# A change to a kernel

A Trainium2 kernel in raw Bass. Each change is traced through the code before it is run; then its result is given, and at the end why.

## The inputs

From the reference program:

~~~python
D_MODEL = 1024
BATCH = 1
SEQ = 256
DEPTH = 2
N_MEM = 256
HEAD_DIM = 64
SWA_HEADS = 8
SWA_KV_HEADS = 2
SWA_GROUP = SWA_HEADS // SWA_KV_HEADS
WINDOW = 128
SB_HEADS = 8
SB_BLOCK = 128
HGRN_HEAD_DIM = 128
HGRN_HEADS = D_MODEL // HGRN_HEAD_DIM
HGRN_CHUNK = 32
XA_HEADS = 4
XA_HEAD_DIM = D_MODEL // XA_HEADS
D_FF = 128 * ((8 * D_MODEL // 3 + 127) // 128)
CONV_WIDTH = 3
ROPE_THETA = 10000.0
EPS = 1e-6
N_EVEN = (DEPTH + 1) // 2
N_ODD = DEPTH // 2
SWA_Q_W = SWA_HEADS * HEAD_DIM
SWA_KV_W = SWA_KV_HEADS * HEAD_DIM
SB_W = SB_HEADS * HEAD_DIM
AB_IN = SWA_Q_W + 2 * SWA_KV_W + 3 * SB_W
AB_OUT = SWA_Q_W + SB_W
N_MIXERS = 2
POOL_WINDOWS = (2, 4, 8, 16)
POOL_GROUPS = len(POOL_WINDOWS)
POOL_GROUP_DIM = D_MODEL // POOL_GROUPS
N_HEADS = 16
N_KV_GROUPS = 4
HEADS_PER_GROUP = N_HEADS // N_KV_GROUPS
HEAD_DIM_2 = D_MODEL // N_HEADS
Q_DIM = N_HEADS * HEAD_DIM_2
KV_DIM = N_KV_GROUPS * HEAD_DIM_2
N_BRANCHES = 3
CMP_STRIDE = 16
CMP_BLOCK = 2 * CMP_STRIDE
def setup_inputs(seed=0):
    out = dict(first_inputs(seed))
    for name, value in second_inputs(seed + 1).items():
        if name != "x":
            out[name + "_2"] = value
    return out
def setup_inputs(seed=0):
    import zlib
    import numpy as np
    out = dict(_drawn_inputs(seed))
    spreads = {}
    factors = {'norm_cross': 8.0,
     'norm_mem': 5.31,
     'swa_q_norm': 5.954,
     'swa_k_norm': 7.579,
     'hgrn_o_norm': 3.441,
     'xa_q_norm': 8.0,
     'xa_k_norm': 7.681,
     'nsa_pe_k_2': 23.017,
     'nsa_pe_v_2': 3.737,
     'swa_sinks': 8.0}
    for name, (base, spread) in spreads.items():
        noise = np.random.default_rng([zlib.crc32(name.encode()), seed]).standard_normal(out[name].shape)
        drawn = base * np.exp(spread * noise) if base else spread * noise
        out[name] = __import__('jax').numpy.asarray(drawn.astype(out[name].dtype))
    for name, factor in factors.items():
        out[name] = (out[name] * factor).astype(out[name].dtype)
    return out
~~~

## The kernel

This version passes the check below. Parts that the changes do not touch are left out, as marked.

~~~python
from contextlib import ExitStack
import concourse.bass as bass
import numpy as np
from concourse import mybir
F32 = mybir.dt.float32
F32R = mybir.dt.float32r
I32 = mybir.dt.int32
U32 = mybir.dt.uint32
ALU = mybir.AluOpType
ACT = mybir.ActivationFunctionType
AX = mybir.AxisListType.X
P = 128
T = 256
D = 1024
NB = D // P
BLK = T
SLOT = 16 * P
QUARTERS = 4
BANKS = 3
RAWS = 6
DEPTH = 4
FF = 22
MOE_FF = 28
EXPERTS = 8
HALF = MOE_FF // 2
ALPHA = 4.0 ** 0.25
NCMP = 15
# ... lines 28 to 41 left out
    for layer in range(2):
# ... lines 43 to 61 left out
PHASES, PER_EXPERT, SLOTS = plan()
# ... lines 63 to 66 left out
CONST = {}
# ... lines 68 to 84 left out
def build(nc, stream, x_in, mem_in, pos_in, params, consts, stage_consts, w1_in, out):
    ctx = ExitStack()
    with ctx:
# ... lines 88 to 90 left out
        def sb(name, cols, dt=F32):
            at = used[0]
            used[0] = at + (cols * 4 + 31) // 32 * 32
            t = nc.alloc_sbuf_tensor_at(name, [P, cols], dt, offset=at)
            placed[name] = at
            return t
        def over(name, first, cols, dt=F32, skip=0):
            return nc.alloc_sbuf_tensor_at(name, [P, cols], dt, offset=placed[first] + skip * 4)
        def sem(name):
            return ctx.enter_context(nc.semaphore(name))
        raw = [sb(f"raw{i}", SLOT) for i in range(RAWS)]
# ... lines 102 to 111 stand in the diff
        par = sb("par", N_PARAM)
        stage = sb("stage", 1024)
        zero = sb("zero", P, F32R)
        small = sb("small", 640)
# ... lines 116 to 131 stand in the diff
            at, size = CONST[name]
            return const[:, at + a:at + (size if n is None else a + n)]
        def R(name, a=0, n=1):
            return par[:, PARAM[name][0] + a:PARAM[name][0] + a + n]
        def W(block, n=1):
            return work[:, block * BLK:(block + n) * BLK]
        def Wc(col, n):
            return work[:, col:col + n]
# ... lines 140 to 143 left out
        def r3(ap, b):
            return ap.rearrange("p (b c) -> p b c", b=b)
        raw_loaded = [sem(f"raw_loaded{i}") for i in range(RAWS)]
        hi_ready = sem("hi_ready")
        lo_ready = [sem(f"lo_ready{i}") for i in range(RAWS)]
        slot_used = sem("slot_used")
        banks_drained = sem("banks_drained")
        gate_act = sem("gate_act")
        act_ready = sem("act_ready")
# ... lines 153 to 174 left out
        rstd_ready = sem("rstd_ready")
# ... lines 176 to 180 left out
        h_ready = sem("h_ready")
# ... lines 182 to 305 left out
        SWA_U, XA_U, NSA_U = 0, (4, 6), 8
# ... lines 307 to 315 left out
        CMP_LANE = 66
        CMP_COLS = (20 * BLK, 24 * BLK)
# ... lines 318 to 353 left out
        def xa_bank(pair):
            return 4 + 2 * pair
        def mem_hi(c):
            return alo[:, c * BLK:(c + 1) * BLK]
        def mem_lo(c):
            return alo[:, (8 + c) * BLK:(9 + c) * BLK] if c < 6 else ahi[:, (2 + c) * BLK:(3 + c) * BLK]
# ... lines 360 to 369 left out
        def breaking_drained(u):
            return 2 * u + 2
        def o_bank(kind, o):
# ... lines 373 to 379 stand in the diff
            return (g % BANKS, (g + 1) % BANKS) if pair == 0 else ((g + 2) % BANKS, 3)
        def value_source(g):
            for name, (source, step) in VALUE_SOURCES.items():
# ... lines 383 to 389 left out
        def source_of(g):
# ... lines 391 to 395 left out
            for layer in range(2):
                s = g - PHASES[f"kv{layer}"].g
# ... lines 398 to 405 left out
        def wait_lo(eng, g, e=0):
            eng.wait_ge(lo_ready[g % RAWS], e * (PER_EXPERT // RAWS) + (g // RAWS + 1))
# ... lines 408 to 411 left out
        def _(sp):
# ... lines 413 to 419 left out
            sp.dma_start(Wc(10752, 256).bitcast(I32), pos_in).then_inc(positions_loaded, 16)
            for k in range(2, RAWS):
                sp.dma_start(raw[k][:, :], stream[source_of(k)]).then_inc(raw_loaded[k], 16)
            def load(g, source):
                sp.wait_ge(slot_used, g + (1 - RAWS))
                sp.dma_start(raw[g % RAWS][:, :], stream[source]).then_inc(raw_loaded[g % RAWS], 16)
# ... lines 426 to 428 left out
            def load_values(g, source, step, half):
                sp.wait_ge(slot_used, g + (1 - RAWS))
                two = stream[source:source + 2 * step].rearrange("(two s) p (b h x) -> p b two s h x", s=step, b=2, h=2)[:, :, :, 0, half]
                sp.dma_start(raw[g % RAWS][:, :].rearrange("p (b two x) -> p b two x", two=2, b=2), two).then_inc(raw_loaded[g % RAWS], 16)
# ... lines 433 to 438 left out
            with sp.Fori(0, EXPERTS) as e:
                for g in range(FIRST, FIRST + PER_EXPERT):
                    sp.wait_ge(slot_used, e * PER_EXPERT + (g + 1 - RAWS))
                    at, half = expert_slot(g)
                    to = raw[g % RAWS]
                    if half is None:
                        sp.dma_start(to[:, :], stream[e * PER_EXPERT + at]).then_inc(raw_loaded[g % RAWS], 16)
                    else:
                        two = stream[bass.ds(e * PER_EXPERT + at, 2)].rearrange("two p (b h x) -> p b two h x", b=2, h=2)
                        sp.dma_start(to[:, :].rearrange("p (b two x) -> p b two x", b=2, two=2), two[:, :, :, half]).then_inc(
# ... lines 449 to 456 left out
        def _(pool):
            def split_lo(g, e=0, odd=0):
                pool.wait_ge(hi_ready, e * PER_EXPERT + (g + 1))
                nc.gpsimd.tensor_tensor(wlo[g % RAWS][:, :], raw[g % RAWS][:, :], whi[hi_at(g, odd)][:, :].bitcast(F32),
                                        ALU.subtract).then_inc(lo_ready[g % RAWS], 1)
# ... lines 462 to 474 left out
        def _(act):
            chain = [0]
            def link(ins):
                chain[0] += 1
                ins.then_inc(act_step, 1)
                act.wait_ge(act_step, chain[0])
            def split_hi(g, e=0, odd=0):
                act.wait_ge(raw_loaded[g % RAWS], e * (16 * PER_EXPERT // RAWS) + 16 * (g // RAWS + 1))
                if g >= DEPTH:
                    act.wait_ge(slot_used, e * PER_EXPERT + (g - DEPTH + 1))
                nc.scalar.activation(whi[hi_at(g, odd)][:, :], raw[g % RAWS][:, :], ACT.Copy).then_inc(hi_ready, 1)
# ... lines 486 to 493 left out
            def norm_act(n, count, eps):
                act.wait_ge(sums_ready, n + 1)
                link(nc.scalar.activation(rstd[:, :], ps[:, 7, 0:BLK], ACT.Ln, scale=1.0 / count, bias=eps_ap(eps)))
                nc.scalar.activation(rstd[:, :], rstd[:, :], ACT.Exp, scale=-0.5).then_inc(rstd_ready, 1)
            def round_quarter(c, src):
                nc.scalar.activation(hh[:, c * 512:(c + 1) * 512], src[:, c * 512:(c + 1) * 512], ACT.Copy).then_inc(hi_done, 1)
# ... lines 500 to 539 left out
            def softmax_act(kind, u0, between=None):
                if between is not None:
                    between[-1]()
                us = units(kind)
                for step in range(len(us) + 2):
# ... lines 545 to 547 left out
                    if step >= 2:
                        u = u0 + step - 2
                        nk = P * key_tiles(kind, us[step - 2][1])
                        act.wait_ge(pt_ready, u + 1)
                        at_least(act, pv_done, u - 1)
                        nc.scalar.activation(r3(PT[u % 2], 4)[:, :, 0:nk], r3(banks(2), 4)[:, :, 0:nk], ACT.Copy).then_inc(pt_copied, 1)
                    if between is not None and step in between:
# ... lines 555 to 561 stand in the diff
                        for s in range(ph.n):
                            if before_last is not None and i == 3 and s == ph.n - 1:
                                before_last()
# ... lines 565 to 584 stand in the diff
                act.dma_start(W(24, 8), mem_in).then_inc(mem_loaded, 16)
                def mem_squares():
                    act.wait_ge(mem_loaded, 16 * (layer + 1))
# ... lines 588 to 591 left out
                def key_squares():
                    act.wait_ge(banks_drained, kv.e + 4)
# ... lines 594 to 599 left out
                def keep_last_values():
                    act.wait_ge(slot_used, kv.g + 12)
                    act.wait_ge(banks_drained, kv.e + 10)
                    nc.scalar.activation(W(26, 2), ps[:, value_banks(f"kv{layer}", 1)[0], :], ACT.Copy).then_inc(banks_drained, 1)
                def keep_turned(pair):
                    u = u0 + pair
                    act.wait_ge(pt_ready, u + 1)
                    nc.scalar.activation(PT[u % 2], banks(xa_bank(pair)), ACT.Copy).then_inc(pt_copied, 1)
# ... lines 608 to 664 left out
            xa_act(0, "ab_out")
            rms_act(3)
            def hg_input():
# ... lines 668 to 674 stand in the diff
            act.wait_ge(hg_lb, 1)
            nc.scalar.activation(small[:, 416:432], small[:, 400:416], ACT.Exp).then_inc(hg_lb_exp, 1)
            hg = PHASES["hg_in"]
# ... lines 678 to 699 left out
            for s in range(hg.n):
                if s in (9, 11):
                    pair = s // 2 - 4
                    act.wait_ge(slot_used, hg.g + s + 1)
# ... lines 704 to 719 left out
                if s == 9:
                    act.wait_ge(hg_s, 3)
                    nc.scalar.activation(HG_A[:, :, 1, :], r3(banks(4), 8), ACT.Copy).then_inc(hg_a, 1)
# ... lines 723 to 725 left out
            nc.scalar.activation(W(24, 8), W(24, 8), ACT.Silu).then_inc(hg_gate, 1)
# ... lines 727 to 752 left out
            out_rstd(3)
            out_round(2)
            out_round(3)
# ... lines 756 to 762 stand in the diff
                                     ACT.Copy).then_inc(pool_first, 1)
            for g in range(QUARTERS):
                act.wait_ge(pool_mixed, g + 1)
                round_quarter(g, hf)
                nc.scalar.activation(x[:, g * 512:(g + 1) * 512], x[:, g * 512:(g + 1) * 512], ACT.Copy, scale=ALPHA).then_inc(pool_scaled, 1)
            split_phase("pool")
# ... lines 769 to 775 stand in the diff
                nc.scalar.activation(small[:, 64:160], ps[:, 7, 0:96], ACT.Sigmoid).then_inc(gates_ready, 1)
            def cmp_hidden_silu():
                act.wait_ge(cmp_bias, 1)
                hidden = [ps[:, 7, 128 + 128 * br:192 + 128 * br].rearrange("p (g n) -> p g n", g=4)[:, :, 0:NCMP] for br in range(2)]
                nc.scalar.activation(small[:, 160:220].rearrange("p (g n) -> p g n", g=4), hidden[0], ACT.Silu, bias=small[:, 280:281])
                nc.scalar.activation(CMP_V.rearrange("p (g n) -> p g n", g=4)[:, :, 0:NCMP], hidden[1], ACT.Silu,
# ... lines 782 to 798 left out
            def few_keep_hi(e, q):
                act.wait_ge(few_turned, e * HALF + (q + 1))
                nc.scalar.activation(few_act(ahi, q), ps[:, 7, 0:2 * P], ACT.Copy).then_inc(few_act_hi, 1)
            def few_keep_y(e):
                act.wait_ge(slot_used, e * PER_EXPERT + (FIRST + PER_EXPERT))
# ... lines 804 to 808 left out
            def few_expert(e):
                for part in range(2):
                    gu, down = PHASES[f"moe_gu{part}"], PHASES[f"moe_down{part}"]
                    for s in range(gu.n):
# ... lines 813 to 816 left out
                        if s % 2:
                            act.wait_ge(slot_used, e * PER_EXPERT + (gu.g + s + 1))
                            act.wait_ge(few_tok, e * HALF + (q + 1))
                            nc.scalar.activation(few_gate(q), ps[:, q % 2, 0:2 * P], ACT.Silu).then_inc(gate_act, 1)
# ... lines 821 to 836 left out
            with act.Else():
                def expert(e, odd):
                    for part in range(2):
                        gu, down = PHASES[f"moe_gu{part}"], PHASES[f"moe_down{part}"]
                        for s in range(gu.n):
                            bank = pair_bank(part * HALF + s)
                            act.wait_ge(slot_used, e * PER_EXPERT + (gu.g + (s | 1) + 1))
                            act.wait_ge(act_ready, e * (2 * HALF) + (gu.a + s - 2))
                            nc.scalar.activation(Wc(512 * ((part * HALF + s) % 4), BLK), ps[:, bank, 0:BLK], ACT.Silu).then_inc(gate_act, 1)
# ... lines 846 to 852 left out
        def _(pe):
# ... lines 854 to 862 left out
            def keep_warm(bank, n):
                for _ in range(n):
                    mm(ps[:, bank, 0:BLK], zero[:, :], zero[:, :].unsqueeze(1).to_broadcast([P, 2, P]), start=True, stop=True)
            def proj_slot(ph, s, e=0, h=None, odd=0, idle=0, norm=None, first=0, src=None):
                g, bank = ph.g + s, (ph.g + s) % BANKS
                hi, lo = whi[hi_at(g, odd)], wlo[g % RAWS]
                wait_lo(pe, g, e)
                if ph.e + s > 2:
                    pe.wait_ge(banks_drained, e * (2 * HALF) + (ph.e + s - 2))
                if norm is not None:
                    keep_warm(bank, 6)
                    pe.wait_ge(rstd_ready, norm + 1)
                keep_warm(bank, idle)
                waits = h is not None and s == first
                by_rows = [(b, c) for b in range(2) for c in range(NB)]
                for b, c in sorted(by_rows, key=lambda bc: bc[1]) if waits else by_rows:
                    if waits and b == 0 and c % 2 == 0:
                        pe.wait_ge(h_ready, QUARTERS * (h - 1) + c // 2 + 1)
                    w = slice((b * NB + c) * P, (b * NB + c + 1) * P)
                    x_hi, x_lo = (t[:, c * BLK:(c + 1) * BLK] for t in (hh, hl)) if src is None else src(c)
# ... lines 883 to 888 stand in the diff
                hi, lo = whi[hi_at(g)], wlo[g % RAWS]
                wait_lo(pe, g)
                if half == 0:
                    pe.wait_ge(banks_drained, ph.e + s - (2 if pair else 1))
                by_in = lambda t, c: t[:, :].rearrange("p (b two c n) -> p c b two n", b=2, two=2, c=NB // 2)[:, c]
                for tt in range(2):
                    to = ps[:, value_banks(name, pair)[tt], :].rearrange("p (two b n) -> p b two n", two=2, b=2)
                    for c in range(NB // 2):
                        n = half * (NB // 2) + c
                        x_hi, x_lo = (t[:, n * BLK:(n + 1) * BLK] for t in (hh, hl)) if src is None else src(n)
                        tokens = slice(tt * P, (tt + 1) * P)
                        last = split_x(to, x_hi[:, tokens], x_lo[:, tokens], by_in(hi, c), by_in(lo, c),
                                       start=half == 0 and c == 0, stop=half == 1 and c == NB // 2 - 1)
                last.then_inc(slot_used, 1)
            def proj_pe(name, h, then=None, idle=0, norm=None):
# ... lines 904 to 911 left out
            def down_slot(ph, s, a0, e=0, odd=0):
                g = ph.g + s
                hi, lo = whi[hi_at(g, odd)], wlo[g % RAWS]
                wait_lo(pe, g, e)
                for c in range(2):
                    m = slice((2 * s + c) * BLK, (2 * s + c + 1) * BLK)
                    pe.wait_ge(act_ready, e * (2 * HALF) + (a0 + 2 * s + c + 1))
                    for b in range(NB):
                        w = slice((c * NB + b) * P, (c * NB + b + 1) * P)
                        last = split_mm(ps[:, 3 + b // 2, (b % 2) * BLK:(b % 2 + 1) * BLK], hi[:, w], lo[:, w], ahi[:, m], alo[:, m],
                                        False, False, skip_group_check=True)
                last.then_inc(slot_used, 1)
            def down_last(ph, s, a0):
                g = ph.g + s
                hi, lo = whi[hi_at(g)], wlo[g % RAWS]
                wait_lo(pe, g)
                pe.wait_ge(act_ready, a0 + 2 * s + 2)
                for b in range(NB):
# ... lines 930 to 934 left out
                    if b % 2:
                        last.then_inc(acc_ready if b < NB - 1 else slot_used, 1)
            def acc_zero(start, stop):
                for b in range(4):
                    last = mm(ps[:, 3 + b, :], zero[:, :], zero[:, :].unsqueeze(1).to_broadcast([P, 4, P]), start=start, stop=stop,
                              skip_group_check=True)
                return last
            def sums_pe(src, bank, wait):
# ... lines 943 to 969 left out
            def layer_norm_pe(i, mean, idle):
                mean()
                keep_warm(7, idle)
                norm_pe(8 + i)
            def ffn_pe(layer, h, norm, idle):
                at_least(pe, acc_drained, QUARTERS * layer)
                for i in range(4):
                    ph = PHASES[f"ffn{layer}_{i}"]
# ... lines 978 to 984 stand in the diff
                            acc_zero(True, False)
                        for s in range(ph.n):
                            if i == 3 and s == ph.n - 1:
# ... lines 988 to 990 left out
            def turn(dst, src):
                return nc.tensor.transpose(dst, src, ident)
            def softmax_pe(kind, u0, o0, q_at, k_at, v_at, cmp=None, between=None):
                us = units(kind)
                branches = 2 if kind == "nsa" else 1
                for step in range(len(us) + 4):
# ... lines 997 to 1027 left out
                    if step >= 4:
# ... lines 1029 to 1045 left out
                        for h in range(4):
                            at = 2 * place(kind, h)
                            for kt in range(kts):
                                last = mm(out_at(h), v_at(g, h, kt, br), pt[:, (at + kt) * P:(at + kt + 1) * P],
                                          start=(h < 2 and kt == 0 and br == 0 and cmp is None), stop=(kt == kts - 1 and br == branches - 1),
                                          skip_group_check=True)
                        last.then_inc(pv_done, 1)
            def xa_pe(layer, h):
                kv, u0 = PHASES[f"kv{layer}"], XA_U[layer]
                mem = lambda c: (mem_hi(c), mem_lo(c))
# ... lines 1056 to 1060 left out
                def scores(pair):
                    pe.wait_ge(heads_ready, 2 + 2 * layer + pair)
# ... lines 1063 to 1068 left out
                def turn_probs(pair):
                    u = u0 + pair
                    pe.wait_ge(probs_ready, u + 1)
                    for n in range(8):
                        last = turn(ps[:, xa_bank(pair) + n // 4, (n % 4) * P:(n % 4 + 1) * P], PROBS[u % 3][:, n * P:(n + 1) * P])
                    last.then_inc(pt_ready, 1)
                def products(pair):
                    u = u0 + pair
                    pe.wait_ge(pt_copied, u + 1)
                    pe.wait_ge(banks_drained, kv.e + 10 + 2 * pair)
                    for hl_ in range(2):
                        for qt in range(2):
                            for eb in range(2):
                                b, n = 2 * hl_ + eb, 2 * (2 * hl_ + qt)
                                for kt in range(2):
                                    last = mm(ps[:, xa_bank(pair) + b // 2, (b % 2) * 256 + qt * P:(b % 2) * 256 + (qt + 1) * P],
                                              Wc(6144 + kt * 1024 + (2 * (2 * pair + hl_) + eb) * P, P),
# ... lines 1086 to 1097 stand in the diff
                        pe.wait_ge(key_squares_folded, layer + 1)
                        head_sums_of(W(32, 8), range(4), 4)
                    if s == 6:
# ... lines 1101 to 1124 left out
            def token_rstd():
                pe.wait_ge(rstd_ready, 1)
# ... lines 1127 to 1197 left out
            def hg_rstd_columns():
                pe.wait_ge(rstd_ready, 5)
# ... lines 1200 to 1258 left out
            hi, lo = whi[hi_at(ph.g)], wlo[ph.g % RAWS]
# ... lines 1260 to 1296 left out
            def hidden_layers():
# ... lines 1298 to 1300 left out
                for br in range(2):
                    for j in range(16):
                        at = CMP_COLS[br] + j % 8 * CMP_LANE + j // 8
# ... lines 1304 to 1315 left out
            def compressed_scores():
# ... lines 1317 to 1319 left out
                for qt in range(2):
                    for h in range(16):
                        g, rows = h // 4, slice(64 * (h % 2), 64 * (h % 2) + 64)
                        at = (qt * 8 + h // 2 % 2 * 4 + g) * NCMP
# ... lines 1324 to 1378 left out
            def few_gather(pair, r, bank):
                takes = few_r[:, FEW_TAKE + pair * 512:FEW_TAKE + (pair + 1) * 512].rearrange("p (e t n) -> p t e n", e=2, t=2)
                for c in range(4):
                    n = 4 * r + c
                    to = ps[:, bank + c // 2, (c % 2) * 256:(c % 2 + 1) * 256].rearrange("p (e n) -> p e n", e=2)
# ... lines 1384 to 1399 left out
            def few_gu(gu, s, e, q):
# ... lines 1401 to 1405 left out
                for c in range(NB // 2):
                    n = e % 2 * NB + s % 2 * 4 + c
                    at = slice(n * P, (n + 1) * P)
# ... lines 1409 to 1417 left out
            def few_down(down, s, e, q, opens, closes):
                g = down.g + s
                hi, lo = whi[hi_at(g, e % 2)], wlo[g % RAWS]
# ... lines 1421 to 1429 left out
            def few_spread(e, r, bank):
                give = few_r[:, FEW_GIVE + e * 256:FEW_GIVE + (e + 1) * 256]
                for c in range(4):
                    n = 4 * r + c
                    to = ps[:, bank + c // 2, (c % 2) * 256:(c % 2 + 1) * 256]
# ... lines 1435 to 1483 left out
            with pe.Else():
# ... lines 1485 to 1492 left out
                def many_gu(gu, s, e, odd, j):
                    g, k = gu.g + s, s % 2
                    hi, lo = whi[hi_at(g, odd)], wlo[g % RAWS]
                    wait_lo(pe, g, e)
                    if k == 0:
                        pe.wait_ge(banks_drained, e * (2 * HALF) + (gu.e + s - 2))
                        for i in range(2):
                            mm(ps[:, pair_bank(j + i), :], zero[:, :], zero[:, :].unsqueeze(1).to_broadcast([P, 4, P]), start=True, stop=False,
                               skip_group_check=True)
# ... lines 1502 to 1521 left out
        def _(dve):
            chain, order = [0], [dve_step]
            V = nc.vector
            def step(ins):
                chain[0] = chain[0] + 1
                ins.then_inc(order[0], 1)
            def sync():
                dve.wait_ge(order[0], chain[0])
            def link(ins):
                step(ins)
                sync()
# ... lines 1533 to 1536 left out
            def drain(ph, s, write):
                dve.wait_ge(slot_used, ph.g + s + 1)
                write((ph.g + s) % BANKS, s).then_inc(banks_drained, 1)
# ... lines 1540 to 1653 left out
            def maxima(kind, u, g, scores):
# ... lines 1655 to 1663 left out
                V.tensor_tensor(small[:, s0 + 8:s0 + 12], small[:, s0:s0 + 4], R("sinks", 4 * g, 4), ALU.add).then_inc(negmax_ready, 1)
            def normalise(kind, u, g, qt, br):
# ... lines 1666 to 1670 left out
                if kind == "nsa":
                    at = 64 + qt * 48 + g * 12
# ... lines 1673 to 1697 left out
            def sliding_kept(u):
# ... lines 1699 to 1702 left out
                if u % 2:
                    dve.wait_ge(o_drained, sliding_drained(u))
                    V.memset(small[:, 639:640], 0.0).then_inc(h_ready, 1 if u == 1 else 2)
                if u == 3:
                    dve.wait_ge(o_drained, breaking_drained(u))
                    V.memset(small[:, 638:639], 0.0).then_inc(h_ready, 1)
            def evacuate(blocks, col, outputs, width=P):
                b0, n = blocks
                view = lambda t: t[:, :].rearrange("p (b c) -> p b c", b=NB)[:, b0:b0 + n, col:col + width]
                src = outputs[:, 0:n * width].rearrange("p (b c) -> p b c", b=n)
                link(V.tensor_copy(view(hh), src))
                V.tensor_tensor(view(hl), src, view(hh).bitcast(F32), ALU.subtract).then_inc(o_drained, 1)
            def conv_ffn(layer, l, alpha, after=None):
                conv = l is not None
                for i in range(4):
# ... lines 1718 to 1722 left out
                    first = 0 if i == 0 else HALF
                    for s in range(ph.n):
                        bank = (ph.g + s) % BANKS
                        buf = Wc(512 * bank, 512)
                        f = Wc(1536 + 256 * bank, 256)
                        dve.wait_ge(slot_used, ph.g + s + 1)
                        if conv:
                            for b in range(2):
                                p0 = b * FF + first + s
                                step(V.tensor_scalar(buf[:, b * BLK:(b + 1) * BLK], ps[:, bank, b * BLK:(b + 1) * BLK],
                                                     R("conv_w", l * 132 + 88 + p0), R("conv_b", l * 44 + p0), ALU.mult, ALU.add))
                            sync()
                            for tap in (1, 2):
                                for b in range(2):
                                    p0 = b * FF + first + s
                                    o = buf[:, b * BLK + tap:(b + 1) * BLK]
                                    ins = V.scalar_tensor_tensor(out=o, in0=ps[:, bank, b * BLK:(b + 1) * BLK - tap],
                                                                 scalar=R("conv_w", l * 132 + (2 - tap) * 44 + p0), in1=o,
                                                                 op0=ALU.mult, op1=ALU.add)
# ... lines 1742 to 1745 left out
                            ins.then_inc(banks_drained, 1)
                            split_lo(ph.g + s + AHEAD)
                            dve.wait_ge(banks_drained, ph.e + s + 1)
# ... lines 1749 to 1758 stand in the diff
                        dve.wait_ge(acc_ready, (QUARTERS - 1) * layer + c + 1)
                    else:
                        dve.wait_ge(slot_used, ph.g + ph.n)
                    if after is not None and c == QUARTERS - 1:
                        after(0)
                    V.scalar_tensor_tensor(out=xs(c), in0=xs(c), scalar=alpha, in1=ps[:, 3 + c, :], op0=ALU.mult,
                                           op1=ALU.add).then_inc(acc_drained, 1)
                    if not conv and c in (1, 2):
# ... lines 1767 to 1771 left out
                if after is not None:
# ... lines 1773 to 1775 left out
            def split_act(s, f):
                at = slice(s * BLK, (s + 1) * BLK)
                link(V.tensor_copy(ahi[:, at], f))
                V.tensor_tensor(alo[:, at], f, ahi[:, at].bitcast(F32), ALU.subtract).then_inc(act_ready, 1)
            def xa(layer, before):
                mem, kv, u0 = W(24, 8), PHASES[f"kv{layer}"], XA_U[layer]
                out = PHASES[before]
                def mem_halves():
                    mem_to_hi = lambda c: step(V.tensor_copy(alo[:, c * 512:(c + 1) * 512], q4(mem, c)))
                    lo_at = lambda c: alo[:, 2048 + c * 512:2560 + c * 512] if c < 3 else ahi[:, 2048:2560]
                    mem_to_lo = lambda c: V.tensor_tensor(lo_at(c), q4(mem, c), alo[:, c * 512:(c + 1) * 512].bitcast(F32),
                                                          ALU.subtract).then_inc(h_ready, 1)
                    sync()
                    staged(mem_to_hi, mem_to_lo)
                def mem_norm():
                    dve.wait_ge(rstd_ready, layer * 4 + 2)
# ... lines 1792 to 1794 left out
                for s in range(out.n):
# ... lines 1796 to 1798 left out
                    drain(out, s, lambda bank, s: V.scalar_tensor_tensor(out=xs(s), in0=xs(s), scalar=1.0, in1=ps[:, bank, :],
                                                                         op0=ALU.mult, op1=ALU.add))
# ... lines 1801 to 1807 left out
                def scale_heads(heads, blk, gain, r, after):
                    dve.wait_ge(xa_rstd, 3 * layer + after)
                    for h in heads:
                        for c in range(2):
                            ins = V.scalar_tensor_tensor(out=W(blk + 2 * h + c), in0=W(blk + 2 * h + c), scalar=R(gain, 2 * layer + c),
                                                         in1=W(r + h), op0=ALU.mult, op1=ALU.mult)
# ... lines 1814 to 1820 stand in the diff
                for s in range(12):
                    if s == 8:
                        maxima("xa", u0, 0, r3(banks(xa_bank(0)), 4))
                    if s == 10:
                        maxima("xa", u0 + 1, 0, r3(banks(xa_bank(1)), 4))
                    split_lo(kv.g + s + AHEAD)
                    if s == 4:
                        dve.wait_ge(xa_key_squares, layer + 1)
                        heads = W(32, 8).rearrange("p (n b c) -> p n b c", n=4, b=2)
                        V.tensor_tensor(heads[:, :, 0], heads[:, :, 0], heads[:, :, 1], ALU.add).then_inc(key_squares_folded, 1)
# ... lines 1831 to 1849 left out
                    if 4 <= s < 8:
                        if s == 4:
                            dve.wait_ge(h_ready, QUARTERS * (4 + 6 * layer))
                        dve.wait_ge(banks_drained, kv.e + s + 1)
                        link(V.tensor_tensor(q4(hf, s - 4), W(16 + 2 * (s - 4), 2), W(16 + 2 * (s - 4), 2), ALU.mult))
                        fold_into(512 * (s - 4), 512 * (s - 4) + BLK, BLK).then_inc(xa_squares, 1)
                for pair in range(2):
                    dve.wait_ge(pv_done, u0 + pair + 1)
                    evacuate((4 * pair, 4), 0, banks(xa_bank(pair)), BLK)
                    dve.wait_ge(o_drained, XA_O[layer] + pair + 1)
                    V.memset(small[:, 638 + pair:639 + pair], 0.0).then_inc(h_ready, 2)
                proj_add(f"o{layer}", square=4 * layer + 3)
            def attention_whole(outputs):
                dve.wait_ge(o_drained, outputs)
                V.memset(small[:, 639:640], 0.0).then_inc(h_ready, QUARTERS)
# ... lines 1865 to 1962 left out
            b, q, key = W(8, 8), W(0, 8), W(32, 8)
# ... lines 1964 to 1999 left out
            def keep(k):
# ... lines 2001 to 2003 left out
                at = 0 if lv == "diag" else lv
# ... lines 2005 to 2252 left out
            with dve.If(few_flag(dve)):
# ... lines 2254 to 2268 left out
                def keep_gathered(pair, r):
                    dve.wait_ge(gathered_ps, 2 * pair + r + 1)
                    kept = [keep_x_hi(r, odd, 5) for odd in range(2)]
                    for odd in range(2):
                        lo = keep_x_lo(r, odd, 5, kept[odd])
# ... lines 2274 to 2282 left out
                for odd in range(2):
                    if odd == 0:
                        dve.wait_ge(gathered_ps, 1)
                    first = keep_x_hi(0, odd, 5)
# ... lines 2287 to 2397 left out
def _constants():
# ... lines 2399 to 2402 left out
    first = (i % 64) < 32
# ... lines 2404 to 2434 left out
    for layer in range(2):
# ... lines 2436 to 2480 left out
~~~

## The check

Each version is built for the chip and then run in the instruction-level simulator with its race detector on. The run must end, and the outputs must be finite and agree with the reference within bounds. A version can fail by a data race, a semaphore race, a deadlock, NaN or inf, wrong values, a read of memory that it has not written, or a refusal by the build. The simulator fills memory that was never written with NaN and refuses most reads of bytes that still belong to an earlier tile.

## Change 1, to the kernel above

~~~diff
--- before.py
+++ after.py
@@ -102,10 +102,10 @@
         wlo = [over(f"wlo{i}", f"raw{i}", SLOT, F32R) for i in range(RAWS)]
         whi = [sb(f"whi{i}", SLOT, F32R) for i in range(DEPTH)]
         x = sb("x", NB * BLK)
-        hh = sb("hh", NB * BLK, F32R)
-        hl = sb("hl", NB * BLK, F32R)
-        ahi = sb("ahi", HALF * BLK, F32R)
-        alo = sb("alo", HALF * BLK, F32R)
+        h_pair = sb("h_pair", 2 * NB * BLK, F32R)
+        hh, hl = h_pair[:, 0:NB * BLK], h_pair[:, NB * BLK:]
+        a_pair = sb("a_pair", 2 * HALF * BLK, F32R)
+        ahi, alo = a_pair[:, 0:HALF * BLK], a_pair[:, HALF * BLK:]
         hf = sb("hf", NB * BLK)
         rstd = sb("rstd", BLK)
         const = sb("const", N_CONST)
@@ -116,16 +116,16 @@
         idx = sb("idx", 16, U32)
         few = sb("few", 1, I32)
         work = sb("work", 52 * BLK)
-        probs_t = over("probs_t", "ahi", 2048)
-        hg_values = over("hg_values", "ahi", 2048)
-        hg_d0 = over("hg_d0", "ahi", 2048, skip=2048)
-        hg_d1 = over("hg_d1", "ahi", 2048, skip=4096)
+        probs_t = over("probs_t", "a_pair", 2048)
+        hg_values = over("hg_values", "a_pair", 2048)
+        hg_d0 = over("hg_d0", "a_pair", 2048, skip=2048)
+        hg_d1 = over("hg_d1", "a_pair", 2048, skip=4096)
         mask_r = over("mask_r", "stage", 512, F32R)
         few_r = over("few_r", "work", 12288, F32R)
         ident_r = over("ident_r", "const", P, F32R)
-        rope_tmp = over("rope_tmp", "alo", 4 * BLK)
-        sb_z = over("sb_z", "alo", 3072)
-        sb_t = over("sb_t", "ahi", 1536, skip=2048)
+        rope_tmp = over("rope_tmp", "a_pair", 4 * BLK, skip=HALF * BLK)
+        sb_z = over("sb_z", "a_pair", 3072, skip=HALF * BLK)
+        sb_t = over("sb_t", "a_pair", 1536, skip=2048)
         ps = ctx.enter_context(nc.psum_tensor("ps", [P, 8, 512], F32))
         assert used[0] <= nc.sbuf_base, (used[0], nc.sbuf_base)
         def C(name, a=0, n=None):
@@ -373,7 +373,15 @@
             return 4 + o % 2
         def hi_at(g, odd=0):
             return (g + odd * PER_EXPERT) % DEPTH
+        def kv_banks(s):
+            return (2, 3) if s % 2 == 0 else (0, 1)
+        def gu_banks(s):
+            return (0, 1) if s % 2 == 0 else (2, 7)
+        def both_parts(bank, n=1):
+            return ps[:, bank:bank + n, :].rearrange("p b (x t) -> p b t x", x=2)
         def value_banks(name, pair=0):
+            if name in ("kv0", "kv1"):
+                return kv_banks(pair)
             if name == "nsa_in":
                 return 2, (PHASES[name].g + 6) % BANKS
             g = PHASES[name].g + VALUES[name]
@@ -555,7 +563,7 @@
                         between[step]()
                 if kind != "swa":
                     load_log_exp()
-            def ffn_act(layer, conv, before_last=None):
+            def ffn_act(layer, before_last=None):
                 for i in range(4):
                     ph = PHASES[f"ffn{layer}_{i}"]
                     if ph.kind == "down":
@@ -565,20 +573,12 @@
                             split_hi(ph.g + s + DEPTH)
                         continue
                     for s in range(ph.n):
-                        if conv:
-                            gate = Wc(512 * ((ph.g + s) % BANKS), BLK)
-                            act.wait_ge(banks_drained, ph.e + s + 1)
-                            nc.scalar.activation(gate, gate, ACT.Silu).then_inc(gate_act, 1)
-                        else:
-                            silu_gate(ph, s)
+                        gate = Wc(512 * ((ph.g + s) % BANKS), BLK)
+                        act.wait_ge(banks_drained, ph.e + s + 1)
+                        nc.scalar.activation(gate, gate, ACT.Silu).then_inc(gate_act, 1)
                         split_hi(ph.g + s + DEPTH)
                     if i == 2:
                         load_log_exp()
-            def silu_gate(ph, s):
-                bank = (ph.g + s) % BANKS
-                act.wait_ge(slot_used, ph.g + s + 1)
-                act.wait_ge(act_ready, ph.a + s - 2)
-                nc.scalar.activation(Wc(512 * bank, BLK), ps[:, bank, 0:BLK], ACT.Silu).then_inc(gate_act, 1)
             def xa_act(layer, before):
                 u0, kv = XA_U[layer], PHASES[f"kv{layer}"]
                 act.wait_ge(h_ready, QUARTERS * (2 + 6 * layer))
@@ -668,7 +668,7 @@
                 for c in range(QUARTERS):
                     act.wait_ge(acc_drained, c + 1)
                     round_gained(c, 8)
-            ffn_act(0, True, hg_input)
+            ffn_act(0, hg_input)
             for c in range(QUARTERS):
                 x_squares(c)
             act.dma_start(stage[:, :], stage_consts[STAGE["hgrn"]]).then_inc(stage_loaded, 16)
@@ -756,7 +756,7 @@
             act.dma_start(stage[:, :], stage_consts[STAGE["pool"]]).then_inc(stage_loaded, 16)
             xa_act(1, "hg_out")
             rms_act(7)
-            ffn_act(1, True)
+            ffn_act(1)
             for g in range(QUARTERS):
                 act.wait_ge(acc_drained, QUARTERS + g + 1)
                 nc.scalar.activation(pool_sums(1)[:, 2 * g:2 * g + 2, POOL_PAD:POOL_PAD + 1], xb(2 * g, 2).rearrange("p (b t) -> p b t", b=2)[:, :, 0:1],
@@ -769,7 +769,7 @@
             layer_norm_act(0)
             act.dma_start(stage[:, :], stage_consts[STAGE["nsa"]]).then_inc(stage_loaded, 16)
             act.dma_start(Wc(8192, 4480), w1_in).then_inc(w1_loaded, 16)
-            ffn_act(2, False)
+            ffn_act(2)
             layer_norm_act(1)
             def branch_gates():
                 act.wait_ge(gates_ps, 1)
@@ -883,6 +883,32 @@
                     last = split_mm(ps[:, bank, b * BLK:(b + 1) * BLK], hi[:, w], lo[:, w], x_hi, x_lo,
                                     c == 0 and not (waits and b), c == NB - 1, skip_group_check=waits)
                 last.then_inc(slot_used, 1)
+            def h_both(c):
+                return h_pair[:, :].rearrange("p (two n t) -> p two n t", two=2, t=BLK)[:, :, c], 0
+            def mem_both(c):
+                if c < 6:
+                    return r3(a_pair[:, :], 2 * HALF)[:, HALF + c:HALF + c + NB + 1:NB, :], 0
+                return r3(a_pair[:, :], 2 * HALF)[:, 2 + c:HALF + c + 1:HALF - 2, :], 1
+            def pair_slot(ph, s, two, h=None, idle=0, norm=None, first=0, both=h_both):
+                g = ph.g + s
+                hi, lo = whi[hi_at(g)], wlo[g % RAWS]
+                wait_lo(pe, g)
+                pe.wait_ge(banks_drained, ph.e + s - 1)
+                if norm is not None:
+                    keep_warm(two[0], 6)
+                    pe.wait_ge(rstd_ready, norm + 1)
+                keep_warm(two[0], idle)
+                waits = h is not None and s == first
+                by_rows = [(b, c) for b in range(2) for c in range(NB)]
+                for b, c in sorted(by_rows, key=lambda bc: bc[1]) if waits else by_rows:
+                    if waits and b == 0 and c % 2 == 0:
+                        pe.wait_ge(h_ready, QUARTERS * (h - 1) + c // 2 + 1)
+                    w = slice((b * NB + c) * P, (b * NB + c + 1) * P)
+                    x_both, x_hi = both(c)
+                    to = ps[:, two[b], :].rearrange("p (x t) -> p x t", x=2)
+                    mm(to, hi[:, w], x_both, start=c == 0, stop=False, skip_group_check=True)
+                    last = mm(to[:, x_hi], lo[:, w], x_both[:, x_hi], start=False, stop=c == NB - 1, skip_group_check=True)
+                last.then_inc(slot_used, 1)
             def value_slot(name, s, src=None):
                 ph = PHASES[name]
                 g, (pair, half) = ph.g + s, divmod(s - VALUES[name], 2)
@@ -978,7 +1004,10 @@
                     if ph.kind == "gu":
                         for s in range(ph.n):
                             first = i == 0 and s == 0
-                            proj_slot(ph, s, h=h if i == 0 else None, idle=idle if first else 0, norm=norm if first else None)
+                            if layer == 2:
+                                pair_slot(ph, s, gu_banks(s), h=h if i == 0 else None, idle=idle if first else 0, norm=norm if first else None)
+                            else:
+                                proj_slot(ph, s, h=h if i == 0 else None, idle=idle if first else 0, norm=norm if first else None)
                         a0 = ph.a
                     else:
                         if i == 1:
@@ -1086,12 +1115,12 @@
                                               PT[u % 2][:, (n + kt) * P:(n + kt + 1) * P], start=(kt == 0), stop=(kt == 1))
                     last.then_inc(pv_done, 1)
                 for s in range(12):
-                    if 4 <= s < 8:
-                        proj_slot(kv, s, h=h + 1, first=4)
-                    elif s >= 8:
+                    if s >= 8:
                         value_slot(f"kv{layer}", s, src=mem)
+                    elif s >= 4:
+                        pair_slot(kv, s, kv_banks(s), h=h + 1, first=4)
                     else:
-                        proj_slot(kv, s, h=h, src=mem)
+                        pair_slot(kv, s, kv_banks(s), h=h, both=mem_both)
                     if s == 1:
                         folded_norm_pe(3 + 4 * layer)
                     if s == 4:
@@ -1749,10 +1778,15 @@
                             dve.wait_ge(gate_act, ph.a + s + 1)
                             link(V.tensor_tensor(f, buf[:, 0:BLK], buf[:, BLK:2 * BLK], ALU.mult))
                         else:
+                            for b in range(2):
+                                ins = V.tensor_reduce(r3(buf, 2)[:, b:b + 1], both_parts(gu_banks(s)[b]), AX, ALU.add)
+                                if b == 0:
+                                    step(ins)
+                            ins.then_inc(banks_drained, 1)
                             split_lo(ph.g + s + AHEAD)
+                            dve.wait_ge(banks_drained, ph.e + s + 1)
                             dve.wait_ge(gate_act, ph.a + s + 1)
-                            V.tensor_tensor(f, buf[:, 0:BLK], ps[:, bank, BLK:2 * BLK], ALU.mult).then_inc(banks_drained, 1)
-                            dve.wait_ge(banks_drained, ph.e + s + 1)
+                            link(V.tensor_tensor(f, buf[:, 0:BLK], buf[:, BLK:2 * BLK], ALU.mult))
                         split_act(s, f)
                 for c in range(QUARTERS):
                     if c < QUARTERS - 1:
@@ -1814,7 +1848,7 @@
                     return ins
                 def keep(s):
                     at = 2 * s if s < 4 else 16 + 2 * (s - 4)
-                    drain(kv, s, lambda bank, s: V.tensor_copy(W(at, 2), ps[:, bank, :]))
+                    drain(kv, s, lambda bank, s: V.tensor_reduce(r3(W(at, 2), 2), both_parts(kv_banks(s)[0], 2), AX, ALU.add))
                 def keep_values(tt, pair):
                     drain(kv, 9 + 2 * pair, lambda bank, s: V.tensor_copy(W(24 + 4 * tt + 2 * pair, 2),
                                                                           ps[:, value_banks(f"kv{layer}", pair)[tt], :]))
~~~

### Trace

1. Hunks in order.
- Allocation: `hh`/`hl` become halves of `h_pair`, `ahi`/`alo` halves of `a_pair`; overlays are rebased on `a_pair`.
- `kv_banks` gives (2,3)/(0,1), `gu_banks` (0,1)/(2,7); `both_parts` is a PSUM view; `value_banks` returns `kv_banks(pair)` for kv phases.
- `ffn_act` loses `conv`; `silu_gate` is removed with its waits on `slot_used` and `act_ready`; three call sites follow.
- `pair_slot`, `h_both`, `mem_both`: two banks per slot, wait `banks_drained >= ph.e + s - 1`.
- `ffn_pe` layer 2 and `xa_pe` slots 0..7 use `pair_slot`.
- Vector non-conv FFN branch and `keep(s)` sum the two halves with `tensor_reduce`.

2. Layout. `hh` is 2048 columns (8192 bytes), `ahi` 3584 (14336 bytes), both multiples of 32, so every address stays. `rope_tmp` and `sb_z` with `skip=HALF * BLK` land on the old `alo` start. `hg_d1` spans columns 4096..6144 of 7168, as before.

3. Operands. `mem_both(0)`: blocks 14:23:8 = 14, 22; `mem_hi(0)` is block 14, `mem_lo(0)` block 14+8 = 22, `x_hi` = 0. c=5: 19, 27, the last of 28. c=6: 8:21:12 = 8, 20; `mem_lo(6)` = `ahi` block 8, `mem_hi(6)` = 20, `x_hi` = 1. c=7: 9, 21. All right. The first matmul has 512 output columns, one bank. For c=6,7 the halves are swapped, but both halves are summed, so the total is hi·x_hi + hi·x_lo + lo·x_hi. `start=c == 0` covers the whole of each block's own bank. `tensor_reduce` has one PSUM input, an SBUF output [P,2,256] or [P,1,256] against [P,b,256,2]: shapes agree. `kv_banks(s)[0]` with n=2 gives banks 2,3 or 0,1, contiguous.

4. kv bank reuse inside the phase. `keep(s)` raises `banks_drained` to kv.e+s+1. Slot 2 (banks 2,3) waits kv.e+1, the drain of slot 0; slot 7 (0,1) waits kv.e+6, the drain of slot 5. Value slot 8, pair 0, banks 2,3, waits `ph.e + 8 - 1` = kv.e+7, the drain of slot 6, last user of 2,3. Slot 10, pair 1, banks 0,1, waits kv.e+8, the drain of slot 7. Each reuse is covered. The xa banks 4..7 are disjoint from these.

5. kv entry. Slot 0 waits kv.e-1, all previous drains but the last. The last slot of `ab_out`/`hg_out` used bank (kv.g-1)%3, which must avoid 2 and 3 unless another wait holds. With h given, the first matmul also waits `h_ready` from `mem_halves`; `keep_warm(two[0], 0)` issues nothing. Where `mem_halves` stands relative to the last drain is in lines left out, as is `plan()`. The even-first choice (2,3) here against (0,1) in `gu_banks` cannot be checked against g. Slot 1 waits kv.e, everything drained. On exit the next phase's `proj_slot` waits e+s-2; `products` waits kv.e+10 and kv.e+12 first on TensorE, which covers both value pairs if the output projection follows it.

6. FFN layer 2, `buf` write against earlier readers. `buf = Wc(512 * bank, 512)`, period 3. The new reduce at slot s overwrites what the multiply of slot s-3 read; that multiply is under `link`, so VectorE waited for it. It also overwrites the gate ScalarE wrote at s-3; VectorE waited `gate_act >= ph.a + s - 2` at that trip. The removed `act_ready` wait protected a ScalarE write into `buf` against the VectorE read of s-3; the Silu now waits on `banks_drained` from slot s, later than that linked read. The removed `slot_used` wait guarded a PSUM read that ScalarE no longer makes.

7. Is the gate complete when Silu reads it? b=0 writes `buf[:, 0:BLK]` and increments `dve_step`; b=1 writes the second half and increments `banks_drained`. ScalarE waits `banks_drained >= ph.e + s + 1` and reads the b=0 output, signalled by the later instruction only. The Trainium skill, PSUM page, states the VectorE queue is strict FIFO and that engine-attached increments fire on completion; b=0 stands ahead of b=1 on that queue, and neither reads what the other wrote. The multiply is preceded by `dve.wait_ge(banks_drained, ph.e + s + 1)` and the `gate_act` wait, so its same-engine read of the b=1 output has a semaphore. The extra `step` raises `chain` and `dve_step` together; the `link` syncs both.

8. Counts. Old branch: one `banks_drained`, one `gate_act`, one `act_ready` per slot. New: the same. Slot s on TensorE waits ph.e+s-1, the reduce of s-2, whose own wait is `slot_used` of s-2. Silu s needs reduce s; `split_hi(g+s+4)` follows and needs `slot_used` s+1, already met. VectorE calls `split_lo(g+s+AHEAD)` before its `gate_act` wait, as the conv branch orders it; the hi it needs, g+s+AHEAD, is issued by ScalarE after Silu s+AHEAD-4, which is earlier than s when AHEAD < 4. `AHEAD` is left out. No cycle appears in the printed waits.

9. gu banks. s=0: 0,1; s=1: 2,7; s=2: 0,1 after the drain of 0; s=3: 2,7 after the drain of 1. Accumulator banks 3..6 are avoided. Phase i=0 has 14 slots (`first = HALF` for the next), last s=13 on 2,7. Phase i=2 slot 0 waits e-1, the drain of s=12 on 0,1, which it reuses; slot 1 waits e, the drain of s=13. The remaining 22-14 = 8 slots end on 2,7; the down phase before the next user waits `act_ready` for every slot, which follows each reduce.

10. Bank 7 is new to this phase. Before: `layer_norm_pe` and `norm_act` use `ps[:, 7, 0:BLK]` for layer norm 0. Slot 1 writes bank 7 after slot 0 waited on `h_ready` for all four quarters, or on `rstd_ready` if norm is set; the Ln read precedes `rstd_ready` through `link`. Normalised h follows rstd, so the read is done, provided h is produced from rstd; that call is left out. After: layer norm 1 writes bank 7 after the down phase, whose `act_ready` waits follow the last reduce of bank 7. Banks 0,1 at slot 0: the preceding pool phase's use is left out; slot 0 waits e-1 and `h_ready` from a layer norm that consumes the pool result.

11. Names. `h_both` and `mem_both` read `h_pair`/`a_pair`; writers through `hh`, `hl`, `ahi`, `alo` now write the same tensors. `mem_halves` writes `alo` 0..3584 and `ahi` 2048..2560, blocks 14..27 and 8, 9, exactly those read. The strided read of blocks 8 and 20 spans blocks between but addresses only those two. Slicing an AP again (`hh[:, :]`, `.bitcast`) is an ordinary view.

12. Weighing. No printed line yields a certain fault. The riskiest new access is kv slot 0 writing banks 2,3 after only kv.e-1 drains, held further by `pe.wait_ge(h_ready, ...)`; next is bank 7 in `gu_banks`, closed by the `h_ready` wait before and `act_ready` after. A PSUM race at the kv entry is the likeliest failure if one exists; the forecast is a pass.

Verdict before the run: it passes the check (chance of passing: 66 in 100).

### Result

The version passed the check. It also gave the right result on a Trainium2 chip.

## Why change 1 passed

A near version read memory that it had not written, or went out of bounds:

~~~text
RuntimeError: Attempt to read data for sbuf tensor a_pair_71 (id: 29) accessed memory that's potentially conflicting with
  - alo_70 (line 94, 
~~~

From that version to this one (the hunks that bear on the fault; 3 others are left out):

~~~diff
--- before.py
+++ after.py
@@ -103,10 +103,8 @@
         whi = [sb(f"whi{i}", SLOT, F32R) for i in range(DEPTH)]
         x = sb("x", NB * BLK)
-        hh = sb("hh", NB * BLK, F32R)
-        hl = sb("hl", NB * BLK, F32R)
-        h_pair = over("h_pair", "hh", 2 * NB * BLK, F32R)
-        ahi = sb("ahi", HALF * BLK, F32R)
-        alo = sb("alo", HALF * BLK, F32R)
-        a_pair = over("a_pair", "ahi", 2 * HALF * BLK, F32R)
+        h_pair = sb("h_pair", 2 * NB * BLK, F32R)
+        hh, hl = h_pair[:, 0:NB * BLK], h_pair[:, NB * BLK:]
+        a_pair = sb("a_pair", 2 * HALF * BLK, F32R)
+        ahi, alo = a_pair[:, 0:HALF * BLK], a_pair[:, HALF * BLK:]
         hf = sb("hf", NB * BLK)
         rstd = sb("rstd", BLK)
@@ -119,14 +117,14 @@
         few = sb("few", 1, I32)
         work = sb("work", 52 * BLK)
-        probs_t = over("probs_t", "ahi", 2048)
-        hg_values = over("hg_values", "ahi", 2048)
-        hg_d0 = over("hg_d0", "ahi", 2048, skip=2048)
-        hg_d1 = over("hg_d1", "ahi", 2048, skip=4096)
+        probs_t = over("probs_t", "a_pair", 2048)
+        hg_values = over("hg_values", "a_pair", 2048)
+        hg_d0 = over("hg_d0", "a_pair", 2048, skip=2048)
+        hg_d1 = over("hg_d1", "a_pair", 2048, skip=4096)
         mask_r = over("mask_r", "stage", 512, F32R)
         few_r = over("few_r", "work", 12288, F32R)
         ident_r = over("ident_r", "const", P, F32R)
-        rope_tmp = over("rope_tmp", "alo", 4 * BLK)
-        sb_z = over("sb_z", "alo", 3072)
-        sb_t = over("sb_t", "ahi", 1536, skip=2048)
+        rope_tmp = over("rope_tmp", "a_pair", 4 * BLK, skip=HALF * BLK)
+        sb_z = over("sb_z", "a_pair", 3072, skip=HALF * BLK)
+        sb_t = over("sb_t", "a_pair", 1536, skip=2048)
         ps = ctx.enter_context(nc.psum_tensor("ps", [P, 8, 512], F32))
         assert used[0] <= nc.sbuf_base, (used[0], nc.sbuf_base)
~~~

The new matmuls take both halves of the moving operand in one access: `h_both` reads `h_pair`, `mem_both` reads `a_pair`. The weak spot is the name under which those bytes are written. In the near version `a_pair = over("a_pair", "ahi", 2 * HALF * BLK, F32R)` was a second tensor laid over `ahi` and `alo`. `mem_halves` wrote through `alo` and `ahi`, and the read came through `a_pair`. The message names that pair: a read of `a_pair_71` conflicting with `alo_70`. The reader is likely the first `mem_both` matmul, whose blocks 14 and 22 lie in the `alo` half.

The deciding rule is the simulator's, shown by the message: most reads of bytes that still belong to another tensor are refused, and this one was. The line `ahi, alo = a_pair[:, 0:HALF * BLK], a_pair[:, HALF * BLK:]` makes writer and reader one tensor. `hh, hl = h_pair[:, 0:NB * BLK], h_pair[:, NB * BLK:]` does the same for `h_both`. A failure on `h_pair` in the near version is not shown; its message names `a_pair`.

Addresses do not move: 8192 and 14336 bytes are multiples of 32, and `skip=HALF * BLK` puts `rope_tmp` and `sb_z` on the old `alo` start. The near version addressed the same bytes, so its fault is likely one of naming only; its chip behaviour was not run.

The trace in hindsight. The forecast was right. Step 11 holds the point the near version exposes: writers through `ahi` and `alo` now write the tensor that `mem_both` reads. Steps 3, 4 and 9 recount correctly. Step 12 ranked the kv entry race and bank 7 as riskiest, above the naming check of step 11. Steps 5, 8 and 10 rested on left-out lines (`plan()`, the place of `mem_halves`, `AHEAD`, the layer norm call). The pass, with the race detector on, settles those doubts for the simulator, and the chip run gave the right result.

To carry over. When a change reads two neighbouring SBUF buffers through one wider access, check that the reader and the last writer of those bytes before it use the same tensor. Slices of one allocation satisfy the simulator, while a read through an overlay of bytes written under another name was refused here.
